# A change to a kernel

A Trainium2 kernel in raw Bass. Each change is traced through the code before it is run; then its result is given, and at the end why.

## The inputs

From the reference program:

~~~python
D_MODEL = 1024
BATCH = 1
SEQ = 256
DEPTH = 2
DN_HEADS = 4
DN_HEAD_DIM = 128
DN_WIDTH = DN_HEADS * DN_HEAD_DIM
DN_CONV = 4
DN_CHUNK = 64
SWA_HEADS = 8
SWA_HEAD_DIM = 64
SWA_WIDTH = SWA_HEADS * SWA_HEAD_DIM
DILATED_CONFIGS = ((128, 1), (512, 4), (2048, 16))
ATTN_BLOCK = 128
ROPE_THETA = 500000.0
ROPE_DIM = SWA_HEAD_DIM // 4
D_MIX = DN_WIDTH + SWA_WIDTH
IN_SPLITS = (3 * DN_WIDTH, DN_WIDTH, DN_HEADS, DN_HEADS, SWA_WIDTH, SWA_WIDTH, SWA_WIDTH)
IN_WIDTH = sum(IN_SPLITS)
D_FF = 2816
FFN_CONV = 3
NORM_EPS = 1e-6
DEPTH_2 = 1
HEAD_DIM = D_MODEL // 16
GLA_HEADS = 4
GLA_DK = HEAD_DIM // 2
GLA_DV = HEAD_DIM
GLA_GATE_RANK = 16
GLA_GATE_TAU = 16.0
GLA_CHUNK = 64
CONV_CH = 4 * HEAD_DIM
CONV_GROUPS = 4
CONV_WIDTH = 31
DIFF_HEADS = 4
DIFF_D = HEAD_DIM
Q_BLOCK = 128
D_MIX_2 = GLA_HEADS * GLA_DV + CONV_CH + DIFF_HEADS * 2 * DIFF_D
N_IN = sum(IN_SPLITS_2)
N_GROUPS = 4
EXPERTS_PER_GROUP = 4
N_EXPERTS = N_GROUPS * EXPERTS_PER_GROUP
TOP_K = 2
def setup_inputs(seed=0):
    out = dict(first_inputs(seed))
    for name, value in second_inputs(seed + 1).items():
        if name != "x":
            out[name + "_2"] = value
    return out
def setup_inputs(seed=0):
    import zlib
    import numpy as np
    out = dict(_drawn_inputs(seed))
    spreads = {}
    factors = {'post_ffn_norm': 2.752,
     'mix_norm_g_2': 5.645,
     'gla_gate_b_2': 8.0,
     'gla_norm_g_2': 42.7,
     'conv_b_2': 29.059,
     'conv_norm_g_2': 200.0,
     'conv_norm_b_2': 200.0,
     'diff_qnorm_g_2': 8.0,
     'diff_knorm_g_2': 8.0,
     'diff_lq2_2': 8.0,
     'diff_lk2_2': 8.0,
     'diff_subln_g_2': 153.756,
     'ffn_norm_g_2': 16.119,
     'router_group_b_2': 109.532,
     'router_expert_b_2': 135.128}
    for name, (base, spread) in spreads.items():
        noise = np.random.default_rng([zlib.crc32(name.encode()), seed]).standard_normal(out[name].shape)
        drawn = base * np.exp(spread * noise) if base else spread * noise
        out[name] = __import__('jax').numpy.asarray(drawn.astype(out[name].dtype))
    for name, factor in factors.items():
        out[name] = (out[name] * factor).astype(out[name].dtype)
    return out
~~~

## The kernel

This version passes the check below. Parts that the changes do not touch are left out, as marked.

~~~python
from contextlib import ExitStack
import concourse.bass as bass
import numpy as np
from concourse import mybir
ALU = mybir.AluOpType
ACT = mybir.ActivationFunctionType
AX_X = mybir.AxisListType.X
F32 = mybir.dt.float32
F32R = mybir.dt.float32r
P = 128
S = 256
NT = S // P
D = 1024
KD = D // P
# ... lines 15 to 17 left out
DNH, CONV = 4, 4
FF = 2816
NP_FF = FF // P
# ... lines 21 to 25 left out
GH, GDK, GDV, GRANK, GTAU = 4, 32, 64, 16, 16.0
GB = 16
# ... lines 28 to 35 left out
SLOTS = 3
T_Z, T_BQ, T_BV, T_WOUT, T_UP = 12, 16, 24, 28, 36
DOWN_LAG = 2
LAYER_TILES = T_UP + 3 * NP_FF
# ... lines 40 to 77 left out
PAIRS = 2
PEEL = 2 * DOWN_LAG
GLU_LOOPS = (NP_FF - PEEL) // PAIRS
assert (NP_FF - PEEL) % PAIRS == 0 and SLOTS == 3
CREDITS = PAIRS
HALF = D // 2
MIX_ORDER = (4, 5, 6, 7, 0, 1, 2, 3)
LAYER_SUMS = (2, 4)
# ... lines 86 to 97 left out
def columns(*widths):
    at, out = 0, {}
# ... lines 100 to 103 left out
C_COLS, C_W = columns(
# ... lines 105 to 108 left out
A_COLS, A_W = columns(
# ... lines 110 to 134 left out
        self.region, self.width, self.at = region, width, 0
# ... lines 136 to 143 left out
def block_program(nc, xt, wtiles, etiles, consts, packa, packf, packb, packp, out):
    v, a, pl, t = nc.vector, nc.scalar, nc.gpsimd, nc.tensor
    ctx = ExitStack()
    with ctx:
        def sb(name, *shape):
            return ctx.enter_context(nc.sbuf_tensor(name, [P, *shape], F32))
# ... lines 150 to 158 left out
        def sem(name):
            return ctx.enter_context(nc.semaphore(name))
# ... lines 161 to 170 left out
        act_both, act_hi, act_lo = split("act", KD, S)
# ... lines 172 to 176 left out
        x_sum, x_rms, x_inv = sb("x_sum", NT), sb("x_rms", NT), sb("x_inv", NT)
        y_sum, y_part, y_rms, y_inv = sb("y_sum", NT * 2), sb("y_part", NT), sb("y_rms", NT), sb("y_inv", NT)
        mix = sb("mix", KD, S)
        ARENA = 23060
        credit = sb("credit", 24)
        region = sb_at("region", ARENA)
        sizes = {"region": ARENA, "h": D * NT, "y": D * NT}
# ... lines 184 to 189 stand in the diff
        qkvc = ar.take(12, S)
        qkvs = ar.take(12, S)
        post_mix, post_ffn = region[:, 0:D], region[:, 2 * D:3 * D]
        sqk, ropet, raw = sq, y, h
        zs = ar.take(DNH, S)
# ... lines 195 to 201 left out
        spt = region[:, ar.at - 8 * S:ar.at - 2 * S].rearrange("p (j s) -> p j s", j=6)
# ... lines 203 to 224 left out
        glu_v = ar.take(PAIRS, S)
        glu_a = ar.take(PAIRS, S)
        glu_p = ar.take(PAIRS, S)
# ... lines 228 to 267 left out
        ar.at = SORTED
# ... lines 269 to 309 left out
        at = 0
# ... lines 311 to 335 left out
        psum = ctx.enter_context(nc.psum_tensor("bank", [P, 8, 512], F32))
        bank = [psum[:, i, :] for i in range(8)]
        def token_sums(banks, c):
            return psum[:, banks[c]:banks[c] + 2, :].rearrange("p b d -> p (b d)")
        def sums_in(engine, r, c, j, last):
            if 2 * c + j < 2 * NT - 1:
                engine.wait_ge(sums_done, r * 3 + 2 * c + j + 1)
            else:
                engine.wait_ge(tile_done, last)
        def expert_sums_in(engine, p, n, j):
            if (n, j) != (len(blocks_of(p)) - 1, 1):
                engine.wait_ge(*y_done(finished(p - 1) - p + 2 * n + j + 1))
            else:
# ... lines 349 to 359 stand in the diff
            return cst[rows_, first + i * w:first + (i + 1) * w]
        def pa_(name, i=0, w=1, rows_=slice(0, P)):
            return pa[rows_, A_COLS[name][0] + i:A_COLS[name][0] + i + w]
        def pf_(name, i=0):
            return pf[:, bass.ds(F_COLS[name][0] + i, 1)]
        def pb_(name, i=0, w=1, rows_=slice(0, P)):
            return pb[rows_, B_COLS[name][0] + i:B_COLS[name][0] + i + w]
        ident, ones, bd64, eps = cc("ident"), cc("ones256")[:, 0:P], cc("bd64"), cc("eps")
# ... lines 368 to 371 left out
        tile_done = sem("tile_done")
        dve_chain, pool_chain = sem("dve_chain"), sem("pool_chain")
        pre_sq, pre_std, pre_inv, pre_scaled, pre_turned = (
            sem(f"pre_{n}") for n in ("sq", "std", "inv", "scaled", "turned"))
        sums_done, post_sq, post_part, post_std, post_in = (
            sem(n) for n in ("sums_done", "post_sq", "post_part", "post_std", "post_in"))
        h_hi, h_lo = (sem(f"h_{n}") for n in ("hi", "lo"))
        thin_hi, thin_lo = sem("thin_hi"), sem("thin_lo")
        x_ready = sem("x_ready")
        mix_ready, mix_hi, mix_lo = (sem(f"mix_{n}") for n in ("ready", "hi", "lo"))
# ... lines 382 to 404 left out
        ffn_free = sem("ffn_free")
        ffn_chain = sem("ffn_chain")
        glu_first = sem("glu_first")
        glu_ready, gelu_done, hid_done = sem("glu_ready"), sem("gelu_done"), sem("hid_done")
        prod_done, hi_done = sem("prod_done"), sem("hi_done")
# ... lines 410 to 469 left out
        def second_tensor(pe, tile_in, product, wblock, project, project_two, project_tokens, token_product, lengths, spread, turn, keep_warm, transpose, scores):
            halves = bd64.rearrange("p (a b) -> p a b", b=64)[:, :, 0]
# ... lines 472 to 478 left out
            for u in range(U_WOUT):
# ... lines 480 to 501 left out
                if u == U_SCORES:
                    pe.wait_ge(ki_ready, 1)
                    for b in range(1, NGB):
                        at = (b - 1) % 8 * GH * GB
# ... lines 506 to 509 left out
                if u == U_SCORES + 2:
                    pe.wait_ge(st_copied, 1)
                    for b in range(P // GB + 1, NGB):
                        at = (b - P // GB - 1) * GH * GB
# ... lines 514 to 516 left out
                if U_WITHIN <= u < U_WITHIN + NT:
# ... lines 518 to 520 left out
                    for r in range(GB):
                        at = (jt * GB + r) * GH
# ... lines 523 to 552 left out
            for i in range(8 + 5):
# ... lines 554 to 572 left out
                j, odd = divmod(i - 3, 2)
# ... lines 574 to 583 left out
                j, odd = divmod(i - 4, 2)
# ... lines 585 to 594 left out
                j, odd = divmod(i - 5, 2)
# ... lines 596 to 608 left out
            for k in range(KD):
                n = T2 + U_WOUT + k
                tile_in(n)
                pe.wait_ge(mix_lo, DEPTH * KD + k + 1)
# ... lines 613 to 674 left out
            def expert_down(i, between=None):
# ... lines 676 to 682 left out
                for jj in range(DOWNS):
                    w_ = weights_in(E_AT[(p, e, UPS + jj)])
                    for n, b in enumerate(blocks_of(p)):
                        still = hid_both[:, :, hidden_place(i, n), jj * P:(jj + 1) * P]
# ... lines 687 to 742 left out
        def second_scalar(act, pre_root, pre_hi, softplus, refill_hi):
            def refill(u):
                refill_hi(T2 // SLOTS, u)
            def mix_part(k):
                a.activation(act_hi[:, k, :], mix[:, k, :], ACT.Copy).then_inc(mix_hi, 1)
            act.wait_ge(packb_in, 16)
            a.activation(thin_w_hi[:, 0:KD * GRANK], pb_("wglr", 0, KD * GRANK), ACT.Copy).then_inc(thin_hi, 1)
            def gate(j):
                a.activation(c_sg[:, j, :], bank[(CONV_VALUES[j] + 1) % 4][:, 0:S], ACT.Sigmoid).then_inc(u_evac, 1)
            for u in range(U_WOUT):
                src = bank[u % 4]
                act.wait_ge(tile_done, T2 + u + 1)
                if u < 2:
                    a.activation((g_q, g_k)[u], src[:, 0:S], ACT.Copy, scale=(GDK ** -0.5, 1.0)[u]).then_inc(u_evac, 1)
# ... lines 757 to 763 left out
                elif u < U_DQ:
                    if u % 2:
                        for c in range(NT):
                            a.activation(g_v[:, c, :], bank[(u - 1 + c) % 4][:, 0:S], ACT.Copy).then_inc(u_evac, 1)
                elif u < U_DV:
                    i = u - U_DQ
                    a.activation(d_sq[:, i, :], src[:, 0:S], ACT.Square).then_inc(dsq_ready, 1)
                    a.activation(d_raw[:, i, :], src[:, 0:S], ACT.Copy).then_inc(u_evac, 1)
# ... lines 772 to 813 left out
                if u in (U_DQ + 4, U_DQ + 8):
                    b = (u - U_DQ - 4) // 4
                    act.wait_ge(dn_sum, b + 1)
                    a.activation(d_rms[:, 16 * b:16 * b + 16], bank[6 + b][:, 0:16], ACT.Sqrt, bias=eps,
                                 scale=1.0 / 64).then_inc(dn_std, 1)
# ... lines 819 to 826 left out
            for i in range(8 + 5):
# ... lines 828 to 838 left out
                j, odd = divmod(i - 3, 2)
# ... lines 840 to 844 left out
                j, odd = divmod(i - 4, 2)
# ... lines 846 to 858 left out
            for j in range(2):
                act.wait_ge(cn_ready, j + 1)
                a.activation(mix[:, 2 + j, :], c_y[:, j, :], ACT.Silu, bias=pb_("cnb", j),
                             scale=pb_("cng", j)).then_inc(conv_mix, 1)
# ... lines 863 to 899 left out
            def silu(i):
# ... lines 901 to 904 left out
                for n, b in enumerate(blocks_of(p)):
                    a.activation(e_act[:, hidden_place(i, n), :], bank[n][:, 0:S], ACT.Silu,
                                 scale=gs[:, b, 0:1]).then_inc(ex_act.sem, 1)
# ... lines 908 to 942 left out
        def second_vector(dve, pre_scale, pre_lo, softplus, refill_lo, part_lo):
            def refill(u):
                refill_lo(T2 // SLOTS, u)
# ... lines 946 to 981 left out
            def query_decays():
                by_block = g_c[:].rearrange("p (b r) -> p b r", r=GB)
                dve.wait_ge(gc_ready, 1)
                v.tensor_tensor(g_qe[:, GB:].rearrange("p (b r) -> p b r", r=GB),
                                by_block[:, 0:NGB - 1, GB - 1].unsqueeze(2).to_broadcast([P, NGB - 1, GB]),
                                by_block[:, 1:NGB, :], ALU.subtract).then_inc(qe_ready, 1)
# ... lines 988 to 1086 left out
            for i in range(8 + 2):
# ... lines 1088 to 1102 left out
                j, odd = divmod(i - 2, 2)
                if 0 <= j < DFH and odd == 0:
                    difference(j)
                if i < 2:
                    some_taps(CW, CW) if i else some_taps(3, 4)
                    if i == 1:
                        ch.dep()
                        v.memset(credit[:, 17:18], 0.0).then_inc(cy_ready, 1)
# ... lines 1111 to 1131 left out
            for c in range(NT):
                for j in range(2):
                    part = slice(j * HALF, (j + 1) * HALF)
                    sums_in(dve, 2 * DEPTH, c, j, T2 + U_EXP)
                    v.tensor_tensor(x[:, c, part], x[:, c, part], bank[SECOND_SUMS[c] + j], ALU.add).then_inc(x_half.sem, 1)
# ... lines 1137 to 1140 left out
            def parted_lo(c):
                dve.wait_ge(*xs_hi(c + 1))
                v.tensor_tensor(x_parts[:, 1, c, :], x[:, c, :], x_parts[:, 0, c, :].bitcast(F32), ALU.subtract).then_inc(xs_lo.sem, 1)
# ... lines 1144 to 1194 left out
            v.tensor_tensor(r_e[:], r_log[:, :, 0:NG], b4(r_max), ALU.subtract).then_inc(r_sub.sem, 1)
            def gathered_lo(out_, src, hi, k):
                dve.wait_ge(*ga_hi(k + 1))
                v.scalar_tensor_tensor(out_, src, pb_("ffn", k % KD), hi.bitcast(F32), ALU.mult, ALU.subtract).then_inc(ga_lo.sem, 1)
            def weight_lo(n):
                dve.wait_ge(*e_hi(n + 1))
                w_ = weight_slot(n)
                v.tensor_tensor(w_[:, 1], raw_slot(n), w_[:, 0].bitcast(F32), ALU.subtract).then_inc(e_lo.sem, 1)
# ... lines 1203 to 1206 left out
            def local_scores():
# ... lines 1208 to 1219 left out
                v.tensor_tensor(r_d, r_l2, r_l1, ALU.subtract).then_inc(r_sub.sem, 1)
# ... lines 1221 to 1248 left out
            def hidden_lo(i):
                p, e = STEPS[i]
                for n in range(len(blocks_of(p))):
                    at_ = hidden_place(i, n)
                    dve.wait_ge(*ex_hi(hidden_count(i - 1) + n + 1))
                    v.tensor_tensor(hid_lo[:, at_, :], bank[2 + n if p == 0 else 1][:, 0:S], hid_hi[:, at_, :].bitcast(F32),
                                    ALU.subtract).then_inc(ex_lo.sem, 1)
            def result_lo(p):
                for n in range(len(blocks_of(p))):
                    for j in range(2):
                        dve.wait_ge(*y_hi(finished(p - 1) + 2 * n + j + 1))
                        y_ = y_parts[y_place(p, n)][:, :, j * HALF:(j + 1) * HALF]
                        v.tensor_tensor(y_[:, 1], acc_bank(p, n, j), y_[:, 0].bitcast(F32), ALU.subtract).then_inc(y_lo.sem, 1)
# ... lines 1262 to 1283 left out
            for j in range(2):
                for c in range(NT):
                    part = slice(j * HALF, (j + 1) * HALF)
                    dve.wait_ge(*sc_done(2 * j + c + 1))
                    v.tensor_tensor(x[:, c, part], x[:, c, part], bank[TOKEN_SUMS + 2 * c + j], ALU.add).then_inc(ex_add.sem, 1)
        def second_pool(pool):
            ch = Chain(pool, pool_chain, DEPTH * POOL_LINKS)
            pool.wait_ge(h_lo, DEPTH * 16 + KD)
# ... lines 1292 to 1325 left out
            pool.wait_ge(mix_lo, DEPTH * KD + KD)
# ... lines 1327 to 1330 left out
        def _(sp):
# ... lines 1332 to 1357 left out
            for j in range(2):
                for c in range(NT):
                    part = slice(j * HALF, (j + 1) * HALF)
                    sp.wait_ge(*ex_add(2 * j + c + 1))
                    sp.dma_start(out[:, c, part], x[:, c, part]).then_inc(out_done, 16)
            sp.wait_ge(out_done, 64)
        @block.tensor
        def _(pe):
            def tile_in(n):
                pe.wait_ge(lo_ready, n + 1)
            def product(out_, still, moving, first, last):
                t.matmul(out_, still[:, 0], moving[:, 0], start=first, stop=False)
                t.matmul(out_, still[:, 0], moving[:, 1], start=False, stop=False)
# ... lines 1371 to 1384 stand in the diff
                    mm = product(out_, wblock(s, k), act_both[:, :, k, :], k == 0, k == KD - 1)
                mm.then_inc(tile_done, 1)
            def project_two(n, s, ready):
                for j in range(2):
                    tile_in(n + j)
                for k in range(KD):
                    pe.wait_ge(ready[0], ready[1] + k + 1)
                    for j in range(2):
                        mm = product(bank[j][:, 0:S], wblock((s + j) % SLOTS, k), act_both[:, :, k, :],
                                     k == 0, k == KD - 1)
                        if k == KD - 1:
                            mm.then_inc(tile_done, 1)
            def project_tokens(n, s, half, banks):
                tile_in(n)
                for c in range(NT):
                    here = slice(c * P, (c + 1) * P)
                    for i in range(KD // 2):
                        k, both = half * (KD // 2) + i, slice(i * S, (i + 1) * S)
                        mm = product(banks[c][:, 0:S], act_both[:, :, k, here], w_both[:, :, s, both], k == 0, k == KD - 1)
                mm.then_inc(tile_done, 1)
            def lengths(out_, x_part, select, first=True, last=True):
                n = select.shape[1]
                for c in range(NT):
                    mm = t.matmul(out_[:, c * n:(c + 1) * n], x_part[:, c * P:(c + 1) * P], select,
                                  start=first and c == 0, stop=last and c == NT - 1)
# ... lines 1410 to 1414 left out
                        mm = t.matmul(out_[i * w:(i + 1) * w, c * P:(c + 1) * P],
                                      by_token[:, c * n + i:c * n + i + 1].to_broadcast([P, w]), ident, start=True, stop=True)
                return mm
            def keep_warm(n):
                for _ in range(n):
# ... lines 1420 to 1432 stand in the diff
                lo, j = 64 * (i % 2), i // 2
                t.matmul(b[:, 0:P], q[lo:lo + 64, j, 0:P], k[lo:lo + 64, j, 0:P], start=True, stop=True)
                return t.matmul(b[:, P:3 * P], q[lo:lo + 64, j, P:S], k[lo:lo + 64, j, :], start=True, stop=True)
            pe.wait_ge(consts_in, 16)
            keep_warm(24)
            turn(0, LAYER_SUMS)
            def layer(l):
                pe.wait_ge(packa_in, l * 16 + 16)
                for n in range(T_WOUT):
# ... lines 1442 to 1445 left out
                    if n == 0:
                        project_two(l * LAYER_TILES, 0, (h_lo, l * 16))
                    elif n == 1:
                        pass
                    elif n < T_BV:
                        project(l * LAYER_TILES + n, n % SLOTS, bank[n % 4][:, 0:S])
                    else:
                        project_tokens(l * LAYER_TILES + n, n % SLOTS, n % 2, [bank[n // 2 * 2 % 4 + c] for c in range(NT)])
                    if n == T_Z - 1:
                        pe.wait_ge(thin_lo, l + 1)
                        for k in range(KD):
                            mm = product(bank[4][0:64, S:2 * S], thin_both[:, :, k * 64:(k + 1) * 64], act_both[:, :, k, :],
# ... lines 1458 to 1594 left out
                    t.matmul(bank[6][:, i * P:(i + 1) * P], st1[:, i, :], qg[:, i, :], start=True, stop=False)
                    mm = t.matmul(bank[6][:, i * P:(i + 1) * P], vnew[:, 1, i, :], qkt[:, 2 * i + 1, :],
                                  start=False, stop=True)
                mm.then_inc(rec_pe, 1)
                def head_lengths(c):
                    for i in range(DNH):
# ... lines 1601 to 1611 stand in the diff
                pe.wait_ge(rec_act, l * 7 + 7)
                head_lengths(1).then_inc(on_sum, 1)
                out_part(1)
# ... lines 1615 to 1634 stand in the diff
                for p in range(1, DOWN_LAG):
                    step(r0, 2 * p, p, p % PAIRS, down=False)
                for p in range(DOWN_LAG, PEEL):
                    step(r0 + (p - 1), 1, p, p % PAIRS, start=p == DOWN_LAG)
# ... lines 1639 to 1646 stand in the diff
                layer(l)
            second_tensor(pe, tile_in, product, wblock, project, project_two, project_tokens, token_product, lengths, spread, turn, keep_warm, transpose, scores)
        @block.scalar
        def _(act):
            def make_hi(n, s, loads):
                act.wait_ge(w_in[s], loads * 16)
                a.activation(w_hi[:, s, :], ring[:, s, :], ACT.Copy).then_inc(hi_ready, 1)
            def refill_hi(r, k):
                act.wait_ge(tile_done, r * SLOTS + k + 1)
                make_hi(r * SLOTS + k + SLOTS, k % SLOTS, r + (k // SLOTS + 2))
            def pre_root(i, c):
                a.activation(gained[:, c, :], x[:, c, :], ACT.Square, accum_out=x_sum[:, c:c + 1]).then_inc(pre_sq, 1)
                act.wait_ge(pre_sq, i * NT + c + 1)
# ... lines 1660 to 1672 stand in the diff
                        a.activation(scaled[:, c, j * HALF:(j + 1) * HALF], bank[LAYER_SUMS[c] + j], ACT.Square,
                                     accum_out=y_sum[:, at:at + 1]).then_inc(post_sq, 1)
                        act.wait_ge(post_sq, r * 4 + at + 1)
                        if j == 0:
                            a.activation(y_part[:, c:c + 1], y_sum[:, at:at + 1], ACT.Identity, bias=eps,
                                         scale=1.0 / D).then_inc(post_part, 1)
                        else:
                            act.wait_ge(post_part, r * NT + c + 1)
                            a.activation(y_rms[:, c:c + 1], y_sum[:, at:at + 1], ACT.Sqrt, bias=y_part[:, c:c + 1],
                                         scale=1.0 / D).then_inc(post_std, 1)
            def softplus(step, l, src, bias, scale, sp, lo, hi):
                if step == 0:
                    a.activation(sp[lo:hi, 0, :], src, ACT.Identity, bias=bias, scale=scale).then_inc(sp_act, 1)
                elif step == 1:
                    act.wait_ge(sp_dve, l * 2 + 1)
                    a.activation(sp[lo:hi, 2, :], sp[lo:hi, 1, :], ACT.Exp, scale=-1.0).then_inc(sp_act, 1)
                else:
                    act.wait_ge(sp_dve, l * 2 + 2)
                    a.activation(sp[lo:hi, 4, :], sp[lo:hi, 3, :], ACT.Ln).then_inc(sp_act, 1)
            act.wait_ge(consts_in, 16)
            a.activation(credit[:, 19:20], eps, ACT.Sqrt)
# ... lines 1694 to 1701 left out
            def layer(l):
                def refill(n):
                    refill_hi(l * (LAYER_TILES // SLOTS), n)
# ... lines 1705 to 1710 left out
                for n in range(T_Z):
                    act.wait_ge(tile_done, l * LAYER_TILES + n + 1)
                    a.activation(qkvc[:, n, :], bank[n % 4][:, 0:S], ACT.Copy,
                                 scale=pa_("conv", n * CONV + CONV - 1)).then_inc(conv_first, 1)
                    refill(n)
                    if n == 0:
                        a.activation(thin_w_hi, pa_("wba", 0, KD * 64), ACT.Copy).then_inc(thin_hi, 1)
                    if n >= 1:
                        silu(n - 1)
                for n in range(T_Z, T_WOUT):
                    act.wait_ge(tile_done, l * LAYER_TILES + n + 1)
# ... lines 1722 to 1725 left out
                    elif n < T_BV:
                        a.activation(raw[:, n - T_BQ, :], src[:, 0:S], ACT.Copy).then_inc(proj_evac, 1)
                    elif n % 2:
                        j = (n - T_BV) // 2
                        for c in range(NT):
                            a.activation(vtok[:, c, j * S:(j + 1) * S], bank[(n - 1 + c) % 4][:, 0:S],
                                         ACT.Copy).then_inc(proj_evac, 1)
# ... lines 1733 to 1737 left out
                    if n == T_Z:
                        a.activation(cols[32:36, 1, 0:1], pa_("alog", rows_=slice(32, 36)), ACT.Exp).then_inc(decay_ready, 1)
# ... lines 1740 to 1744 left out
                    if n == T_BQ + 2:
                        act.wait_ge(l2_sum, l + 1)
                        a.activation(l2_rms[:], bank[6][:, 0:2 * DNH * NT], ACT.Sqrt, bias=eps).then_inc(l2_std, 1)
                for i in range(DNH + 1):
                    if i < DNH:
                        act.wait_ge(bc_done, l * 4 + i + 1)
                        a.activation(eg1[:, i, :], bank[i % 2][:, P:S], ACT.Exp)
                        a.activation(bbc[:, i, :], bank[i % 2][:, S:2 * S], ACT.Copy).then_inc(bc_act, 1)
# ... lines 1753 to 1759 left out
                    a.activation(kd[:, i, :], bank[6 + i % 2][:, 2 * P:3 * P], ACT.Copy,
                                 scale=gam[:, i, P - 1:P]).then_inc(tr_act, 1)
                def attend(i):
# ... lines 1763 to 1770 left out
                    if 0 <= j < SWAH:
# ... lines 1772 to 1774 left out
                        a.activation(pt[:, j % 2, :], bank[4][:, 0:3 * P], ACT.Copy).then_inc(att_pt, 1)
                    j = i - 3
                    if j % 2 == 1 and 0 <= j < SWAH:
                        act.wait_ge(att_pv, l * 8 + j + 1)
                        a.activation(mix[:, 4 + j // 2, :], bank[5][:, 0:S], ACT.Copy).then_inc(att_o, 1)
                        a.activation(act_hi[:, 4 + j // 2, :], bank[5][:, 0:S], ACT.Copy).then_inc(att_o, 1)
                for lev in range(1, LEVELS):
                    for g in range(2):
                        act.wait_ge(lev_x, l * 2 * LEVELS + 2 * lev + g + 1)
                        a.activation(xs[:, 4 * g:4 * g + 4, :], bank[6 + g][:, :].rearrange("p (u k) -> p u k", u=4),
                                     ACT.Copy).then_inc(lev_xs, 1)
# ... lines 1786 to 1790 left out
                a.activation(vnew[:, 0], heads(bank[6]), ACT.Copy).then_inc(rec_act, 1)
                attend(LEVELS)
                act.wait_ge(rec_pe, l * 6 + 2)
                a.activation(st1[:], heads(bank[7]), ACT.Copy).then_inc(rec_act, 1)
                act.wait_ge(rec_pe, l * 6 + 3)
                a.activation(ot[:, :, 0:P], heads(bank[0]), ACT.Copy).then_inc(rec_act, 1)
# ... lines 1797 to 1800 left out
                a.activation(vnew[:, 1], heads(bank[7]), ACT.Copy).then_inc(rec_act, 1)
                attend(LEVELS + 3)
                act.wait_ge(rec_pe, l * 6 + 6)
                a.activation(ot[:, :, P:S], heads(bank[6]), ACT.Copy).then_inc(rec_act, 1)
                a.activation(sq[:, 0:4, P:S], heads(bank[6]), ACT.Square).then_inc(rec_act, 1)
                act.wait_ge(on_sum, l + 1)
                a.activation(on_rms[:], bank[1][:, 0:DNH * NT], ACT.Sqrt, bias=eps, scale=1.0 / P).then_inc(on_std, 1)
                refill(T_WOUT)
# ... lines 1809 to 1824 stand in the diff
                        for w, dst in enumerate((glu_g, glu_v)):
                            act.wait_ge(tile_done, r * SLOTS + (k + w + 1))
                            a.activation(dst[:, q, :], bank[UP_BANKS[2 * q + w]][:, 0:S], ACT.Identity,
                                         scale=pf_("conv", p * 6 + w * 3 + 2), bias=pf_("bias", p * 2 + w)).then_inc(glu_first, 1)
                            refill_hi(r, k + w)
# ... lines 1830 to 1855 stand in the diff
                layer(l)
            second_scalar(act, pre_root, pre_hi, softplus, refill_hi)
        @block.vector
        def _(dve):
            def make_lo(n, s):
                dve.wait_ge(hi_ready, n + 1)
                v.tensor_tensor(w_lo[:, s, :], ring[:, s, :], w_hi[:, s, :].bitcast(F32), ALU.subtract).then_inc(lo_ready, 1)
            def refill_lo(r, k):
                make_lo(r * SLOTS + k + SLOTS, k % SLOTS)
            def part_lo(k, src, hi, made, done):
                dve.wait_ge(hi, made)
                v.tensor_tensor(act_lo[:, k, :], src[:, k, :], act_hi[:, k, :].bitcast(F32), ALU.subtract).then_inc(done, 1)
            def pre_scale(i, c):
# ... lines 1869 to 1880 stand in the diff
                    dve.wait_ge(post_sq, r * 4 + 2 * c + j + 1)
                    ch.mark(v.tensor_tensor(gained[:, c, part], bank[LAYER_SUMS[c] + j], post[:, part], ALU.mult))
            def result_add(ch, r, c):
                dve.wait_ge(post_std, r * NT + c + 1)
                ch.mark(v.reciprocal(y_inv[:, c:c + 1], y_rms[:, c:c + 1]))
# ... lines 1886 to 1898 stand in the diff
                    dve.wait_ge(sp_act, l * 3 + 1)
                    v.scalar_tensor_tensor(ab, z, -1.0, z, ALU.mult, ALU.max).then_inc(sp_dve, 1)
                elif step == 1:
                    dve.wait_ge(sp_act, l * 3 + 2)
                    v.tensor_scalar(u, e, 1.0, None, ALU.add).then_inc(sp_dve, 1)
                else:
                    dve.wait_ge(sp_dve, l * 2 + 2)
                    ch.mark(v.scalar_tensor_tensor(ab, u, -1.0, e, ALU.add, ALU.subtract))
# ... lines 1907 to 1913 left out
                    ch.mark(v.tensor_tensor(r, r, ab, ALU.subtract))
# ... lines 1915 to 1917 left out
            for c in range(NT):
                pre_scale(0, c)
# ... lines 1920 to 1922 left out
            pre_lo(0, lambda k: pa_("pre", k), LAYER_SUMS)
            make_lo(2, 2)
            def layer(l):
                ch = Chain(dve, dve_chain, l * DVE_LINKS)
                def refill(n):
                    refill_lo(l * (LAYER_TILES // SLOTS), n)
                for n in range(T_Z):
# ... lines 1930 to 1940 left out
                    if n == 1:
                        dve.wait_ge(thin_hi, l + 1)
                        v.tensor_tensor(thin_w_lo, pa_("wba", 0, KD * 64), thin_w_hi.bitcast(F32), ALU.subtract).then_inc(thin_lo, 1)
# ... lines 1944 to 2029 left out
                for lev in range(LEVELS):
                    if lev >= 1:
                        attend(lev - 1)
                    for g in range(2):
# ... lines 2034 to 2036 left out
                        if lev == 0:
# ... lines 2038 to 2041 left out
                            v.tensor_tensor(tinv[:, us, :], eye, t_ps, ALU.subtract).then_inc(tu_ready, 1)
                        else:
                            dve.wait_ge(lev_y, l * 2 * (LEVELS - 1) + 2 * (lev - 1) + g + 1)
                            dve.wait_ge(tu_ready, l * 2 * LEVELS + 2 * (lev - 1) + g + 1)
                            if lev < LEVELS - 1:
                                v.tensor_tensor(tinv[:, us, :], tinv[:, us, :], t_ps, ALU.subtract)
                            v.tensor_tensor(uinv[:, us, :], uinv[:, us, :], u_ps, ALU.subtract).then_inc(tu_ready, 1)
# ... lines 2049 to 2051 left out
                v.tensor_tensor(resid[:], vb[:].rearrange("p (i c) k -> p i c k", c=NT)[:, :, 1, :],
                                bank[6][:, :].rearrange("p (i k) -> p i k", i=DNH), ALU.subtract).then_inc(rec_dve, 1)
# ... lines 2054 to 2058 left out
                for p in range(SWAH // 2):
                    part_lo(4 + p, mix, att_o, l * 8 + 2 * p + 2, mix_lo)
# ... lines 2061 to 2064 left out
                refill(T_WOUT)
                ch.dep()
                for k in range(DNH + 1):
                    if k < DNH:
                        dve.wait_ge(on_row, l * 4 + (k // 2 * 2 + 2))
                        v.tensor_tensor(mix[:, k, :], ot[:, k, :], bank[k // 2][:, k % 2 * S:k % 2 * S + S],
# ... lines 2071 to 2084 stand in the diff
                            dve.wait_ge(glu_first, (l * NP_FF + p) * 2 + w + 1)
                            for j in range(1, FCONV):
                                if j > 1:
                                    dve.wait_ge(ffn_chain, (l * NP_FF + p) * FFN_LINKS + w + 1)
# ... lines 2089 to 2117 stand in the diff
                assert ch.n == DVE_LINKS, ("DVE_LINKS", ch.n)
            for l in range(DEPTH):
                layer(l)
            second_vector(dve, pre_scale, pre_lo, softplus, refill_lo, part_lo)
        @block.gpsimd
        def _(pool):
# ... lines 2124 to 2126 left out
            for q in range(PAIRS):
                pl.memset(credit[:, 3 * q:3 * q + 1], 0.0).then_inc(hid_done, 1)
                pl.memset(credit[:, 3 * q + 1:3 * q + 2], 0.0).then_inc(ffn_free, 1)
                pl.memset(credit[:, 3 * q + 2:3 * q + 3], 0.0).then_inc(gelu_done, 1)
            def layer(l):
                ch = Chain(pool, pool_chain, l * POOL_LINKS)
                pool.wait_ge(h_lo, l * 16 + KD)
# ... lines 2134 to 2163 left out
                pool.wait_ge(h_lo, l * 16 + 2 * KD)
# ... lines 2165 to 2169 left out
def shape_constants():
    c = np.zeros((P, C_W), np.float32)
    def put(name, value):
        lo, hi = C_COLS[name]
# ... lines 2174 to 2215 left out
def kernel(**inputs):
# ... lines 2217 to 2234 left out
    def put(pack, table, name, value):
        lo, hi = table[name]
# ... lines 2237 to 2239 left out
    for l in range(DEPTH):
# ... lines 2241 to 2246 left out
        up = tiles(w["ffn_up"][l])
        down = rows_of(w["ffn_down"][l])
# ... lines 2249 to 2256 left out
        lo = A_COLS["alog"][0]
        packa[l, 32:32 + DNH, lo] = w["dn_a_log"][l]
        lo = A_COLS["dt"][0]
# ... lines 2260 to 2306 left out
~~~

## The check

Each version is built for the chip and then run in the instruction-level simulator with its race detector on. The run must end, and the outputs must be finite and agree with the reference within bounds. A version can fail by a data race, a semaphore race, a deadlock, NaN or inf, wrong values, a read of memory that it has not written, or a refusal by the build. The simulator fills memory that was never written with NaN and refuses most reads of bytes that still belong to an earlier tile. The race detector takes semaphore waits and drains, with what follows from them, as order. Queue order serves between TensorE's matmuls and transposes, except in the row-tile case below; on another engine it does not order a compute instruction's write after an earlier compute instruction's read, whatever the distance. It also counts as data races, when nothing orders them, two engines on one PSUM bank and 32-partition quadrant, reads included; two matmuls from different row tiles of one tiling mode into one bank and quadrant; and two Pool instructions in which different Q7 cores both read or both write the same 16 partitions, the cores being counted from each operand's start partition. A wait on an engine's compute instruction covers its earlier compute instructions. Most reads of SBUF or PSUM bytes last written under another tensor's name are refused, padding included.

## Change 1, to the kernel above

~~~diff
--- before.py
+++ after.py
@@ -184,6 +184,7 @@
         gid = ctx.enter_context(nc.sbuf_tensor("gid", [P, NG], mybir.dt.int32))
         hid_both, hid_hi, hid_lo = split("hid", 2, S)
         thin_both, thin_w_hi, thin_w_lo = split("thin", KD * 64)
+        last_both, last_hi, last_lo = (a_[..., 0:S] for a_ in (thin_both, thin_w_hi, thin_w_lo))
         scaled = y[:].rearrange("p k s -> p (k s)").rearrange("p (c d) -> p c d", c=NT)
         gained = sq[:].rearrange("p k s -> p (k s)").rearrange("p (c d) -> p c d", c=NT)
         ar = Arena(region, ARENA)
@@ -349,11 +350,9 @@
                 engine.wait_ge(*e_done(E_AT[(p, NPG - 1, E_TILES - 1)] + 1))
         def acc_bank(p, n, j):
             return bank[TOKEN_SUMS + 2 * n + j if p == 0 else 2 + j]
-        def turned(banks, k):
-            at = k // 2 * P
-            return psum[:, banks[k % 2]:banks[k % 2] + NT, at:at + P]
-        def token_rows(a_):
-            return a_.rearrange("p (c t) -> p c t", c=NT)
+        def turned(banks, k, part=slice(0, S)):
+            at = k % (KD // 2) // 2 * S
+            return bank[banks[k // (KD // 2)] + k % 2][:, at + part.start:at + part.stop]
         def cc(name, i=0, w=None, rows_=slice(0, P)):
             first, end = C_COLS[name]
             w = end - first if w is None else w
@@ -1371,14 +1370,15 @@
                 return t.matmul(out_, still[:, 1], moving[:, 0], start=False, stop=last)
             def wblock(s, k):
                 return w_both[:, :, s, k * P:(k + 1) * P]
-            def token_product(banks, still, s, first, last):
-                for c in range(NT):
+            def token_product(banks, still, s, first, last, halves=range(NT)):
+                for c in halves:
                     for j in range(2):
                         mm = product(bank[banks[c] + j], still[:, :, c * P:(c + 1) * P],
                                      w_both[:, :, s, j * HALF:(j + 1) * HALF], first, last)
                         if last and 2 * c + j < 2 * NT - 1:
                             mm.then_inc(sums_done, 1)
-                mm.then_inc(tile_done, 1)
+                if NT - 1 in halves:
+                    mm.then_inc(tile_done, 1)
             def project(n, s, out_):
                 tile_in(n)
                 for k in range(KD):
@@ -1420,13 +1420,15 @@
                     t.matmul(bank[0][:, 0:P], ident, ones, start=True, stop=True)
             def turn(i, banks):
                 for c in range(NT):
-                    pe.wait_ge(pre_scaled, i * NT + c + 1)
-                    for k in (*range(0, KD, 2), *range(1, KD, 2)):
-                        mm = transpose(bank[banks[k % 2] + c][:, k // 2 * P:k // 2 * P + P], scaled[:, c, k * P:(k + 1) * P])
-                        if c == NT - 1 and k >= KD - 2:
-                            mm.then_inc(pre_turned, 1)
+                    for g in range(2):
+                        pe.wait_ge(pre_scaled, (i * NT + c) * 2 + g + 1)
+                        for odd in range(2):
+                            for k in range(g * KD // 2 + odd, (g + 1) * KD // 2, 2):
+                                mm = transpose(turned(banks, k, slice(c * P, (c + 1) * P)), scaled[:, c, k * P:(k + 1) * P])
+                            if c == NT - 1:
+                                mm.then_inc(pre_turned, 1)
                     if c < NT - 1:
-                        keep_warm(4)
+                        keep_warm(2)
             def transpose(out_, in_):
                 return t.transpose(out_, in_, ident)
             def scores(i, q, k, b):
@@ -1601,11 +1603,12 @@
                         mm = t.matmul(bank[1][:, NT * i + c:NT * i + c + 1], sq[:, i, c * P:(c + 1) * P], ones[:, 0:1],
                                       start=True, stop=True)
                     return mm
-                def out_part(i):
+                def out_part(i, halves=range(NT)):
                     k, n = MIX_ORDER[i], T_WOUT + i
-                    tile_in(l * LAYER_TILES + n)
-                    pe.wait_ge(mix_lo, l * KD + i + 1)
-                    token_product(LAYER_SUMS, act_both[:, :, k, :], n % SLOTS, i == 0, i == KD - 1)
+                    if 0 in halves:
+                        tile_in(l * LAYER_TILES + n)
+                        pe.wait_ge(mix_lo, l * KD + i + 1)
+                    token_product(LAYER_SUMS, act_both[:, :, k, :], n % SLOTS, i == 0, i == KD - 1, halves)
                 head_lengths(0)
                 pe.wait_ge(att_o, l * 8 + 8)
                 out_part(0)
@@ -1615,20 +1618,24 @@
                 pe.wait_ge(on_inv, l + 1)
                 for i in range(DNH):
                     spread(bank[i // 2][:, i % 2 * S:i % 2 * S + S], on_rrms[:, NT * i:NT * i + NT]).then_inc(on_row, 1)
-                for i in range(2, KD):
+                for i in range(2, KD - SLOTS):
                     out_part(i)
+                for c in range(NT):
+                    for i in range(KD - SLOTS, KD):
+                        out_part(i, (c,))
                 keep_warm(14)
                 turn(2 * l + 1, LAYER_SUMS)
-                def step(r, k, p, q, up=True, down=True, start=False, stop=False):
+                def step(r, k, p, q, up=True, down=True, start=False, stop=False, halves=range(NT)):
                     if up:
                         pe.wait_ge(ffn_free, l * NP_FF + p + 1)
                         for w in range(2):
                             project(r * SLOTS + (k + w), (k + w) % SLOTS, bank[UP_BANKS[2 * q + w]][:, 0:S])
                         k = k + 2
                     if down:
-                        tile_in(r * SLOTS + k)
-                        pe.wait_ge(hid_done, l * NP_FF + p + 1)
-                        token_product(LAYER_SUMS, hid_both[:, :, q, :], k % SLOTS, start, stop)
+                        if 0 in halves:
+                            tile_in(r * SLOTS + k)
+                            pe.wait_ge(hid_done, l * NP_FF + p + 1)
+                        token_product(LAYER_SUMS, last_both if stop else hid_both[:, :, q, :], k % SLOTS, start, stop, halves)
                 r0 = l * (LAYER_TILES // SLOTS) + T_UP // SLOTS
                 pe.wait_ge(ffn_free, l * NP_FF + 1)
                 project_two(r0 * SLOTS, 0, (h_lo, l * 16 + 8))
@@ -1639,8 +1646,9 @@
                 with pe.Fori(0, GLU_LOOPS) as i:
                     for q in range(PAIRS):
                         step(r0 + i * PAIRS + (q + PEEL - 1), 1, i * PAIRS + (q + PEEL), q)
-                for p in range(NP_FF, NP_FF + DOWN_LAG):
-                    step(r0 + (NP_FF - 1), 1 + p - NP_FF, p, p % PAIRS, up=False, stop=p == NP_FF + DOWN_LAG - 1)
+                for c in range(NT):
+                    for p in range(NP_FF, NP_FF + DOWN_LAG):
+                        step(r0 + (NP_FF - 1), 1 + p - NP_FF, p, p % PAIRS, up=False, stop=p == NP_FF + DOWN_LAG - 1, halves=(c,))
                 keep_warm(14)
                 turn(2 * l + 2, LAYER_SUMS)
             for l in range(DEPTH):
@@ -1660,13 +1668,16 @@
                 a.activation(x_rms[:, c:c + 1], x_sum[:, c:c + 1], ACT.Sqrt, bias=eps, scale=1.0 / D).then_inc(pre_std, 1)
             def pre_hi(at, gain, banks):
                 for k in range(KD):
-                    if k < 2:
-                        act.wait_ge(pre_turned, at // KD * 2 + k + 1)
+                    g, i = divmod(k, KD // 2)
+                    if i < 2:
+                        act.wait_ge(pre_turned, at // KD * 4 + 2 * g + i + 1)
                     else:
                         act.wait_ge(h_lo, at + k - 1)
-                    a.activation(token_rows(act_hi[:, k, :]), turned(banks, k), ACT.Copy, scale=gain(k)).then_inc(h_hi, 1)
-            def post_root(r, last):
+                    a.activation(act_hi[:, k, :], turned(banks, k), ACT.Copy, scale=gain(k)).then_inc(h_hi, 1)
+            def post_root(r, last, between=None):
                 for c in range(NT):
+                    if c == 1 and between:
+                        between()
                     for j in range(2):
                         sums_in(act, r, c, j, last)
                         at = 2 * c + j
@@ -1809,16 +1820,17 @@
                 for k in range(DNH):
                     act.wait_ge(mix_ready, l * 4 + k + 1)
                     a.activation(act_hi[:, k, :], mix[:, k, :], ACT.Copy).then_inc(mix_hi, 1)
-                for k in range(1, KD - 1):
+                for k in range(1, KD - SLOTS):
                     refill(T_WOUT + k)
-                post_root(2 * l, l * LAYER_TILES + T_UP)
+                post_root(2 * l, l * LAYER_TILES + T_UP, lambda: refill(T_UP - 3))
                 act.wait_ge(packf_in, l * 16 + 16)
                 for c in range(NT):
                     act.wait_ge(x_ready, l * 4 + c + 1)
                     pre_root(2 * l + 1, c)
+                refill(T_UP - 2)
                 pre_hi(l * 16 + 8, lambda k: pf_("pre", k), LAYER_SUMS)
                 refill(T_UP - 1)
-                def step(r, k, p, q, up=True, down=True):
+                def step(r, k, p, q, up=True, down=True, late=False):
                     if up:
                         act.wait_ge(gelu_done, l * NP_FF + p + 1)
                         act.wait_ge(hid_done, l * NP_FF + p + 1)
@@ -1830,26 +1842,30 @@
                         act.wait_ge(glu_ready, l * NP_FF + p + 1)
                         a.activation(glu_a[:, q, :], glu_g[:, q, :], ACT.Gelu_apprx_tanh).then_inc(gelu_done, 1)
                         k = k + 2
-                    if down:
+                    if down and not late:
                         refill_hi(r, k)
                     if up:
                         act.wait_ge(prod_done, l * NP_FF + p + 1)
-                        a.activation(hid_hi[:, q, :], glu_p[:, q, :], ACT.Copy).then_inc(hi_done, 1)
+                        a.activation(last_hi if late else hid_hi[:, q, :], glu_p[:, q, :], ACT.Copy).then_inc(hi_done, 1)
+                    if late:
+                        refill_hi(r, k)
                 r0 = l * (LAYER_TILES // SLOTS) + T_UP // SLOTS
                 for p in range(DOWN_LAG):
                     step(r0, 2 * p, p, p % PAIRS, down=False)
                 for p in range(DOWN_LAG, PEEL):
                     step(r0 + (p - 1), 1, p, p % PAIRS)
-                with act.Fori(0, GLU_LOOPS) as i:
+                with act.Fori(0, GLU_LOOPS - 1) as i:
                     for q in range(PAIRS):
                         step(r0 + i * PAIRS + (q + PEEL - 1), 1, i * PAIRS + (q + PEEL), q)
-                for p in range(NP_FF, NP_FF + DOWN_LAG - 1):
-                    step(r0 + (NP_FF - 1), 1 + p - NP_FF, p, p % PAIRS, up=False)
+                for p in range(NP_FF - PAIRS, NP_FF):
+                    step(r0 + (p - 1), 1, p, p % PAIRS, late=p == NP_FF - 1)
+                a.activation(credit[:, 19:20], eps, ACT.Sqrt)
                 post_root(2 * l + 1, (l + 1) * LAYER_TILES)
                 act.wait_ge(packa_in, l * 16 + 32)
                 for c in range(NT):
                     act.wait_ge(x_ready, l * 4 + 2 + c + 1)
                     pre_root(2 * l + 2, c)
+                refill_hi(r0 + (NP_FF - 1), 1)
                 pre_hi(l * 16 + 16, lambda k: pa_("pre", k), LAYER_SUMS)
                 refill_hi(r0 + (NP_FF - 1), DOWN_LAG)
             for l in range(DEPTH):
@@ -1869,12 +1885,14 @@
                 dve.wait_ge(pre_std, i * NT + c + 1)
                 v.reciprocal(x_inv[:, c:c + 1], x_rms[:, c:c + 1]).then_inc(pre_inv, 1)
                 dve.wait_ge(pre_inv, i * NT + c + 1)
-                v.tensor_scalar(scaled[:, c, :], x[:, c, :], x_inv[:, c:c + 1], None, ALU.mult).then_inc(pre_scaled, 1)
+                for j in range(2):
+                    part = slice(j * HALF, (j + 1) * HALF)
+                    v.tensor_scalar(scaled[:, c, part], x[:, c, part], x_inv[:, c:c + 1], None, ALU.mult).then_inc(pre_scaled, 1)
             def pre_lo(at, gain, banks):
                 for k in range(KD):
                     dve.wait_ge(h_hi, at + k + 1)
-                    v.scalar_tensor_tensor(token_rows(act_lo[:, k, :]), turned(banks, k), gain(k),
-                                           token_rows(act_hi[:, k, :]).bitcast(F32), ALU.mult, ALU.subtract).then_inc(h_lo, 1)
+                    v.scalar_tensor_tensor(act_lo[:, k, :], turned(banks, k), gain(k),
+                                           act_hi[:, k, :].bitcast(F32), ALU.mult, ALU.subtract).then_inc(h_lo, 1)
             def result_gain(ch, r, c, post):
                 for j in range(2):
                     part = slice(j * HALF, (j + 1) * HALF)
@@ -1886,13 +1904,14 @@
                 ch.dep()
                 v.scalar_tensor_tensor(x[:, c, :], gained[:, c, :], y_inv[:, c:c + 1], x[:, c, :],
                                        ALU.mult, ALU.add).then_inc(x_ready, 1)
-            def residual(ch, r, i, post):
+            def residual(ch, r, i, post, between=None):
                 for c in range(NT):
                     result_gain(ch, r, c, post)
-                    if c >= 1:
-                        pre_scale(i, c - 1)
                     result_add(ch, r, c)
-                pre_scale(i, NT - 1)
+                    if c == 0 and between:
+                        between()
+                for c in range(NT):
+                    pre_scale(i, c)
             def softplus(step, ch, l, sp, lo, hi):
                 z, ab, e, u, ln, r = (sp[lo:hi, j, :] for j in range(6))
                 if step == 0:
@@ -2071,14 +2090,23 @@
                                         ALU.mult).then_inc(mix_ready, 1)
                     if k >= 1:
                         part_lo(k - 1, mix, mix_hi, l * 4 + k, mix_lo)
-                for k in range(1, KD - 1):
+                for k in range(1, KD - SLOTS):
                     refill(T_WOUT + k)
                 dve.wait_ge(post_in, l * 32 + 32)
-                residual(ch, 2 * l, 2 * l + 1, post_mix)
+                residual(ch, 2 * l, 2 * l + 1, post_mix, lambda: refill(T_UP - 3))
+                refill(T_UP - 2)
                 dve.wait_ge(packf_in, l * 16 + 16)
                 pre_lo(l * 16 + 8, lambda k: pf_("pre", k), LAYER_SUMS)
                 refill(T_UP - 1)
-                def step(r, k, p, q, up=True, down=True):
+                def hidden_part(p, q):
+                    dve.wait_ge(gelu_done, l * NP_FF + p + 1 + CREDITS)
+                    dve.wait_ge(ffn_free, l * NP_FF + p + 1 + CREDITS)
+                    v.tensor_tensor(glu_p[:, q, :], glu_a[:, q, :], glu_v[:, q, :], ALU.mult).then_inc(prod_done, 1)
+                def hidden_low(p, q, hi, lo):
+                    dve.wait_ge(prod_done, l * NP_FF + p + 1)
+                    dve.wait_ge(hi_done, l * NP_FF + p + 1)
+                    v.tensor_tensor(lo, glu_p[:, q, :], hi.bitcast(F32), ALU.subtract).then_inc(hid_done, 1)
+                def step(r, k, p, q, up=True, down=True, late=False):
                     if up:
                         for w, (dst, done) in enumerate(((glu_g, glu_ready), (glu_v, ffn_free))):
                             src = bank[UP_BANKS[2 * q + w]]
@@ -2089,29 +2117,29 @@
                                 ins = v.scalar_tensor_tensor(dst[:, q, j:], src[:, 0:S - j], pf_("conv", p * 6 + w * 3 + 2 - j),
                                                              dst[:, q, j:], ALU.mult, ALU.add)
                                 ins.then_inc(ffn_chain if j < FCONV - 1 else done, 1)
+                            if late and w == 1:
+                                hidden_part(p, q)
                             refill_lo(r, k + w)
                         k = k + 2
+                    if late:
+                        hidden_low(p, q, last_hi, last_lo)
                     if down:
                         refill_lo(r, k)
-                    if up:
-                        dve.wait_ge(gelu_done, l * NP_FF + p + 1 + CREDITS)
-                        dve.wait_ge(ffn_free, l * NP_FF + p + 1 + CREDITS)
-                        v.tensor_tensor(glu_p[:, q, :], glu_a[:, q, :], glu_v[:, q, :], ALU.mult).then_inc(prod_done, 1)
-                        dve.wait_ge(prod_done, l * NP_FF + p + 1)
-                        dve.wait_ge(hi_done, l * NP_FF + p + 1)
-                        v.tensor_tensor(hid_lo[:, q, :], glu_p[:, q, :], hid_hi[:, q, :].bitcast(F32),
-                                        ALU.subtract).then_inc(hid_done, 1)
+                    if up and not late:
+                        hidden_part(p, q)
+                        hidden_low(p, q, hid_hi[:, q, :], hid_lo[:, q, :])
                 r0 = l * (LAYER_TILES // SLOTS) + T_UP // SLOTS
                 for p in range(DOWN_LAG):
                     step(r0, 2 * p, p, p % PAIRS, down=False)
                 for p in range(DOWN_LAG, PEEL):
                     step(r0 + (p - 1), 1, p, p % PAIRS)
-                with dve.Fori(0, GLU_LOOPS) as i:
+                with dve.Fori(0, GLU_LOOPS - 1) as i:
                     for q in range(PAIRS):
                         step(r0 + i * PAIRS + (q + PEEL - 1), 1, i * PAIRS + (q + PEEL), q)
-                for p in range(NP_FF, NP_FF + DOWN_LAG - 1):
-                    step(r0 + (NP_FF - 1), 1 + p - NP_FF, p, p % PAIRS, up=False)
+                for p in range(NP_FF - PAIRS, NP_FF):
+                    step(r0 + (p - 1), 1, p, p % PAIRS, late=p == NP_FF - 1)
                 residual(ch, 2 * l + 1, 2 * l + 2, post_ffn)
+                refill_lo(r0 + (NP_FF - 1), 1)
                 dve.wait_ge(packa_in, l * 16 + 32)
                 pre_lo(l * 16 + 16, lambda k: pa_("pre", k), LAYER_SUMS)
                 refill_lo(r0 + (NP_FF - 1), DOWN_LAG)
~~~

### Trace

1. Hunks in order.
 - `last_both, last_hi, last_lo`: the first 256 columns of the `thin` buffers.
 - `turned`: new map from k to bank and column; `token_rows` is gone.
 - `token_product`: a `halves` argument, with `tile_done` only when half 1 is included.
 - `turn`: waits `pre_scaled` per half row and increments `pre_turned` 4 times; `keep_warm(2)`.
 - `out_part` and the PE `step`: `halves`; the last three output tiles and last two down tiles run c-outer.
 - ACT: `pre_hi` waits, `post_root` with `between`, moved refills, `late`, a shorter Fori, an added Sqrt on `credit[:, 19:20]`.
 - DVE: `pre_scale` in two halves, `pre_lo`, reordered `residual`, `hidden_part`/`hidden_low`, the same loop and refill moves.

2. Does the new `turned` stay in a bank and agree between writer and readers? With `LAYER_SUMS = (2, 4)`: k=0,2 go to bank 2 at columns 0 and 256; k=1,3 to bank 3; k=4,6 to bank 4; k=5,7 to bank 5. c adds 0:128 or 128:256, so the end is 512. PE writes [P,128] parts and ACT/DVE read [P,256], matching `act_hi[:, k, :]`. Shapes and places agree.

3. `pre_turned` counts. Turn i increments at c=1 for (g0,even), (g0,odd), (g1,even), (g1,odd), giving 4i+1 to 4i+4. `pre_hi` waits `at // KD * 4 + 2 * g + i + 1`; for at=l*16+8 the turn is 2l+1. k=0 waits +1 (bank 2 complete), k=1 +2, k=4 +3, k=5 +4. k=2,3,6,7 lie in banks already waited for.

4. Can ACT and DVE or PE meet in a bank during `pre_hi`? k=2 (bank 2) waits `h_lo` at+1, so DVE is at k=1 or waiting: bank 3. k=3 (bank 3) waits at+2: DVE at most in bank 2. k=4 has no `h_lo` wait, but DVE can only be at k=2 or 3, in banks 2 and 3, while ACT uses bank 4. k=5 in bank 5 meets DVE at k=3 or 4 at most. k=6 waits at+5, k=4's low part. PE, still transposing g=1, writes banks 4 and 5 while ACT reads 2 and 3; bank 4 is read only after +3. No shared bank.

5. `pre_scaled`: each `pre_scale` increments twice. PE waits `(i * NT + c) * 2 + g + 1`: 1,2,3,4 for i=0, last 4i+4. The half with j=g covers columns g*512 onward, and k=4g..4g+3 reads those. May turn overwrite sums still being read? `residual` now runs both `result_gain` calls before any `pre_scale`, and `pre_scale` waits `pre_std`, issued by ACT after its Square reads. Banks 2 to 5 are free by then.

6. Does reordering `residual` upset `Chain`? The marks still come gain 0, add 0, gain 1, add 1; `pre_scale` uses `pre_inv`, not `ch`. `DVE_LINKS` is unchanged. ACT's `pre_root` overwrites `gained[:, c]` only after `x_ready`, the completion of its reader.

7. Output projection: tiles 28..35, with i=5,6,7 being tiles 33,34,35 in slots 0,1,2. PE c=0 needs all three live. `refill(T_WOUT + k)` for k=1..4 makes tiles 32..35; tile 35 waits `tile_done` for tile 32, which PE finishes at i=4 with both halves. Tile 36 comes from `refill(33)`, which waits tile 33's `tile_done`, now issued only in c=1. Thus w_hi slot 0 is not overwritten early. Refills 34 and 35 follow in the same order on ACT and DVE.

8. `sums_done`: i=7,c=0 gives 1 and 2, i=7,c=1,j=0 gives 3, and the last uses `tile_done`. `sums_in` expects these. ACT reads bank 2 or 3 while PE writes 3, then 4 and 5. Accumulation groups occupy separate banks, one start each at i=0, so interleaving clears no `has_written` bit of another group.

9. Do the inserted refills deadlock? ACT: Square c=0, Sqrt, make_hi(36), Square c=1. DVE: gain 0, add 0 (`post_std`), make_lo(36), gain 1. PE reaches tile 33's completion without either. Then ACT runs `pre_root` 0 and 1 with DVE adding and scaling, then both do tile 37. No cycle appears.

10. FFN counts: GLU_LOOPS=9. PE runs 9 trips; ACT and DVE run 8, p=4..19, then p=20,21 with `r0+(p-1)`, equal to the loop's `r0+i*2+q+3` at i=8: r0+19, r0+20. In step 21 refills 1 and 2 make layer tiles 100 and 101; k=3 makes 102. Later `refill_hi(r0+21, 1)` makes 103 and `DOWN_LAG` makes 104. Both engines keep that order, as in the old tail.

11. Late step, possible cycle? DVE: filters gate (`glu_ready`), make_lo(100), filters value (`ffn_free`), `hidden_part`. It waits `gelu_done`; ACT reaches Gelu after make_hi(100) and make_hi(101), which need tiles 97 and 98 done and the loads. Slot 2's previous raw tile, 98, had its low part made in step 20. The DMA lines are left out, but no dependence on make_lo(101) is needed. ACT then waits `prod_done`, writes `last_hi`; DVE waits `hi_done`, writes `last_lo`, and only then both refill tile 102. PE's tile 99 needs just hidden 19. This closes.

12. Is `glu_p[:, 1]` overwritten while hidden 19's low part still reads it? ACT step 21 waits `hid_done` at l*22+22, which with two credits means hidden 19 complete; DVE waits the later `gelu_done`. Ordered.

13. `thin` reuse. PE's final p=23 uses `last_both` for hidden 21 after `hid_done` l*22+24, all increments in. p=22 uses hid slot 0 for hidden 20. Both halves of all 256 columns are written first, under the same tensor. The old thin weights were read at T_Z-1, long before, and ACT has since waited for many PE completions. The next writes, next layer n=0 or second part, follow `pre_hi`, whose `pre_turned` covers PE's down reads; DVE's low write follows `thin_hi`. No overwrite is early. The shape `[P,2,256]` fits `still[:, :, c*P:...]`. Whether `...` indexing is accepted depends on builder code not shown.

14. Final down: c=0 finishes tiles 100 and 101 in banks 2 and 3 without `tile_done`; c=1 increments it. Refill 103 waits tile 100's count. ACT Squares banks 2,3 beside PE in 4,5. Up banks were read before hidden 21 existed, so `keep_warm` on bank 0 is free too.

15. Added Sqrt: its target `credit[:, 19:20]` was last written by ACT itself, covered by waits since. Its input `eps` is a loaded constant. Legal and ordered. Any uses of `turn` or `pre_scaled` in the second part are left out; the printed `h_lo` totals there are unchanged.

16. Forecast: no fault found. The riskiest new access is `last_hi` over the thin weights and its later overwrite, closed by `act.wait_ge(pre_turned, at // KD * 4 + 2 * g + i + 1)`. Some risk stays with left-out users of the changed helpers.

Verdict before the run: it passes the check (chance of passing: 87 in 100).

### Result

The version passed the check. It also gave the right result on a Trainium2 chip.

## Why change 1 passed

A near version failed with a data race:

~~~text
RaceCondition: Single-core race (core 0)
WRITE(hid) without proper synchronization with prior op READ(hid) which is PE instruction #2485, but this WRITE is only synchronized with PE instructions through #2480.
Prior Instruction I-2554 :  PE Matmult out=[dt.float32@bank_set+1536:[[4096, 128], [1, 512]]] in=[dt.float32r@w_set+3584:[[6144, 128], [1, 512]], dt.float32r@hid_set+256:[[1024, 128], [1, 128]]] start_tensor_calc=False stop_tensor_calc=False tile_size=(128, 128) tile_position=(0, 0) 
[cut]
~~~

From that version to this one (the hunks that bear on the fault; one other is left out):

~~~diff
--- before.py
+++ after.py
@@ -185,4 +185,5 @@
         hid_both, hid_hi, hid_lo = split("hid", 2, S)
         thin_both, thin_w_hi, thin_w_lo = split("thin", KD * 64)
+        last_both, last_hi, last_lo = (a_[..., 0:S] for a_ in (thin_both, thin_w_hi, thin_w_lo))
         scaled = y[:].rearrange("p k s -> p (k s)").rearrange("p (c d) -> p c d", c=NT)
         gained = sq[:].rearrange("p k s -> p (k s)").rearrange("p (c d) -> p c d", c=NT)
@@ -1637,5 +1636,5 @@
                             tile_in(r * SLOTS + k)
                             pe.wait_ge(hid_done, l * NP_FF + p + 1)
-                        token_product(LAYER_SUMS, hid_both[:, :, q, :], k % SLOTS, start, stop, halves)
+                        token_product(LAYER_SUMS, last_both if stop else hid_both[:, :, q, :], k % SLOTS, start, stop, halves)
                 r0 = l * (LAYER_TILES // SLOTS) + T_UP // SLOTS
                 pe.wait_ge(ffn_free, l * NP_FF + 1)
@@ -1848,5 +1847,5 @@
                     if up:
                         act.wait_ge(prod_done, l * NP_FF + p + 1)
-                        a.activation(hid_hi[:, q, :], glu_p[:, q, :], ACT.Copy).then_inc(hi_done, 1)
+                        a.activation(last_hi if late else hid_hi[:, q, :], glu_p[:, q, :], ACT.Copy).then_inc(hi_done, 1)
                     if late:
                         refill_hi(r, k)
@@ -2104,9 +2103,8 @@
                     dve.wait_ge(ffn_free, l * NP_FF + p + 1 + CREDITS)
                     v.tensor_tensor(glu_p[:, q, :], glu_a[:, q, :], glu_v[:, q, :], ALU.mult).then_inc(prod_done, 1)
-                def hidden_low(p, q):
+                def hidden_low(p, q, hi, lo):
                     dve.wait_ge(prod_done, l * NP_FF + p + 1)
                     dve.wait_ge(hi_done, l * NP_FF + p + 1)
-                    v.tensor_tensor(hid_lo[:, q, :], glu_p[:, q, :], hid_hi[:, q, :].bitcast(F32),
-                                    ALU.subtract).then_inc(hid_done, 1)
+                    v.tensor_tensor(lo, glu_p[:, q, :], hi.bitcast(F32), ALU.subtract).then_inc(hid_done, 1)
                 def step(r, k, p, q, up=True, down=True, late=False):
                     if up:
@@ -2125,10 +2123,10 @@
                         k = k + 2
                     if late:
-                        hidden_low(p, q)
+                        hidden_low(p, q, last_hi, last_lo)
                     if down:
                         refill_lo(r, k)
                     if up and not late:
                         hidden_part(p, q)
-                        hidden_low(p, q)
+                        hidden_low(p, q, hid_hi[:, q, :], hid_lo[:, q, :])
                 r0 = l * (LAYER_TILES // SLOTS) + T_UP // SLOTS
                 for p in range(DOWN_LAG):
~~~

The place most easily broken is hidden 21's store. In ordinary steps `refill_hi(r, k)` stands before `hid_hi[:, q, :]` is written. With k = 3 it waits for the `tile_done` of the down product that reads the same hidden slot two hidden parts earlier. The late step (p = 21, q = 1) moves that refill after the store, so nothing there waits for layer tile 99, which reads hidden 19 from slot 1. The passing version writes `last_hi` and `last_lo`, and the final product reads `last_both if stop`.

The near version kept `hid_hi[:, q, :]`. Its message fits: the read `hid_set+256` is slot 1, hi, token half 0; `w_set+3584` is weight slot 0, lo; `bank_set+1536` is bank 3. That is an odd hidden part in weight slot 0, most likely tile 99. The writer was ordered only through PE #2480, before #2485. The message does not name the writing instruction; it is likely ACT's late Copy.

The `thin` bytes are free: their old weights are read at `T_Z - 1`, and their next writes follow `pre_hi`, whose `pre_turned` waits cover the last down product. The deciding rule, that a write on one engine needs a wait or an explicit drain, with what follows from them, covering another engine's earlier read, comes from the check's text and the message. The chip run was also right.

The trace in hindsight. Steps 11 and 13 carry the forecast. Step 11 places the late store before the refill of tile 102 and step 13 shows the `thin` bytes free. Neither says that tile 99 may still be reading hid slot 1, the reason for the separate buffer, so the central risk is closed only by implication. Step 4 is false in "k=5 in bank 5 meets DVE at k=3 or 4 at most": the last `h_lo` wait was at+2, so DVE may still be at k=2, in bank 2; that is harmless. The result settles step 13's doubt about `...` indexing and step 15's about any left-out users of `turn`. Step 11 left the DMA lines open, and its "only then both refill tile 102" is too strong: ACT's `refill_hi(r, k)` follows its own store of `last_hi` and does not wait for `last_lo`; only DVE's refill follows both stores. That is harmless, since the two touch different buffers.

To carry over. When a refill is moved past a buffer write on the same engine, check whether the refill's `tile_done` wait was also what ordered that write after the matmuls still reading the buffer.
